# A change to a kernel

A Trainium2 kernel in raw Bass. Each change is traced through the code before it is run; then its result is given, and at the end why.

## The inputs

From the reference program:

~~~python
D_MODEL = 1024
BATCH = 1
SEQ = 512
DEPTH = 2
DEC_BATCH = 8
DEC_SEQ = 1
PAST_LEN = 4096
PAGE_SIZE = 128
N_EVEN = (DEPTH + 1) // 2
N_ODD = DEPTH // 2
CHUNK = 64
CONV_W = 4
EPS = 1e-6
DN_HEADS = 4
DN_DK = 128
DN_DV = 128
DN_QK = DN_HEADS * DN_DK
DN_V = DN_HEADS * DN_DV
DN_CONV_DIM = 2 * DN_QK + DN_V
SSM_HEADS = 8
SSM_P = 64
SSM_INNER = SSM_HEADS * SSM_P
SSM_GROUPS = 2
SSM_N = 128
SSM_CONV_DIM = SSM_INNER + 2 * SSM_GROUPS * SSM_N
MIX_EVEN = DN_V + SSM_INNER
IN_EVEN = DN_CONV_DIM + 2 * DN_HEADS + DN_V + SSM_INNER + SSM_CONV_DIM + SSM_HEADS
GLA_HEADS = 4
GLA_DK = 128
GLA_DV = 256
GLA_K = GLA_HEADS * GLA_DK
GLA_V = GLA_HEADS * GLA_DV
GLA_LR = 16
GLA_NORMALIZER = 16.0
IN_ODD = 2 * GLA_K + 2 * GLA_V + GLA_LR
PEER_HEADS = 8
PEER_DQ = 256
PEER_NKEYS = 128
PEER_TOPK = 16
PEER_N = PEER_NKEYS * PEER_NKEYS
PEER_BLOCK = 256
kernel_name = "hybrid_gdn_ssd_gla_peer_step"
~~~

The reference program's inputs, by name, type and shape:

~~~text
x_prompt: float32 [1, 512, 1024]
x_sample: float32 [8, 1, 1024]
state_dn_conv: float32 [1, 8, 3, 1536]
state_dn: float32 [1, 8, 4, 128, 128]
state_ssm_conv: float32 [1, 8, 3, 1024]
state_ssm: float32 [1, 8, 8, 64, 128]
state_gla: float32 [1, 8, 4, 128, 256]
ln_mix: float32 [2, 1024]
ln_ffn: float32 [2, 1024]
ln_final: float32 [1024]
w_in_even: float32 [1, 1024, 3600]
w_out_even: float32 [1, 1024, 1024]
dn_conv_w: float32 [1, 4, 1536]
dn_a_log: float32 [1, 4]
dn_dt_bias: float32 [1, 4]
dn_norm_w: float32 [1, 128]
ssm_conv_w: float32 [1, 4, 1024]
ssm_conv_b: float32 [1, 1024]
ssm_a_log: float32 [1, 8]
ssm_dt_bias: float32 [1, 8]
ssm_d: float32 [1, 8]
ssm_norm_w: float32 [1, 512]
w_in_odd: float32 [1, 1024, 3088]
gla_w_gate2: float32 [1, 16, 512]
gla_b_gate: float32 [1, 512]
gla_norm_w: float32 [1, 256]
w_out_odd: float32 [1, 1024, 1024]
peer_w_q: float32 [2, 1024, 2048]
peer_keys1: float32 [2, 8, 128, 128]
peer_keys2: float32 [2, 8, 128, 128]
peer_u: float32 [2, 16384, 1024]
peer_v: float32 [2, 16384, 1024]
~~~

## The kernel

This version passes the check below. Parts that the changes do not touch are left out, as marked.

~~~python
import concourse.bass as bass
from concourse import mybir
from contextlib import ExitStack
P = 128
D = 1024
KD = D // P
NP_TOK = 512
NS_TOK = 8
T = NP_TOK + NS_TOK
TH = T // 2
GROUPS = NP_TOK // P
EPS = 1e-6
NKEY = 128
TOPK = 16
PH = 8
TILE = 104
# ... lines 17 to 22 stand in the diff
WSLOTS = 4
GEMMS = [("even_in", 28), ("even_out", 8), ("query0", 16), ("odd_in", 24), ("odd_out", 8), ("query1", 16)]
BLOCKS = dict(GEMMS)
BASE = {name: sum(b for _, b in GEMMS[:k]) for k, (name, _) in enumerate(GEMMS)}
NBLOCKS = sum(BLOCKS.values())
# ... lines 28 to 35 left out
def build_program(nc, io):
# ... lines 37 to 40 left out
    X = mybir.AxisListType.X
    ds = bass.ds
    with ExitStack() as ctx:
# ... lines 44 to 46 left out
        def sem(name):
            if name not in sems:
                sems[name] = ctx.enter_context(nc.semaphore(name))
            return sems[name]
        xT = sb("xT", [P, KD, T])
        h_at = nc.sbuf_base
        hT = sb("hT", [P, KD, T])
# ... lines 54 to 68 left out
        arena = sb("arena", [P, ARENA])
        assert nc.sbuf_base == arena_at + 4 * ARENA
        ps = ctx.enter_context(nc.psum_tensor("ps", [P, 8, 512], f32))
        ident = masks[:, IDENT, :]
# ... lines 73 to 83 left out
            def take(self, *shape, dt=f32):
                n = 1
                for x in shape:
                    n *= x
                words = n // 2 if dt == f16 else n
                v = arena[:, self.at:self.at + words]
                self.at += words
                assert self.at <= self.end, (self.at, self.end)
                if dt != f32:
                    v = v.bitcast(dt)
                if len(shape) == 2:
                    v = v.rearrange("p (a b) -> p a b", a=shape[0])
                if len(shape) == 3:
                    v = v.rearrange("p (a b c) -> p a b c", a=shape[0], b=shape[1])
                return v
# ... lines 99 to 170 left out
        ulo = Region(pr.at).take_r("u_lo", 2, JG * KD, P)
        uring = pr.take(2, JG * KD, P)
# ... lines 173 to 176 left out
        stage = [pr.take(NKEY, TILE) for _ in range(2)]
        h0 = pr.at
        hot_i = pr.take(3, GT, NKEY)
        hot_j = pr.take(3, GT, NKEY)
# ... lines 181 to 184 left out
        ex = Region(r0 + NKEY * TILE, h0)
        hhi = ex.take_r("h_hi", KD, T)
        uhi = ex.take_r("u_hi", 2, JG * KD, P)
        vlo = Region(ex.at).take_r("v_lo", 2, JG, D)
        vring = ex.take(2, JG, D)
        ex = Region(r0, r0 + NKEY * TILE)
        vhi = ex.take_r("v_hi", 2, JG, D)
        gring = ex.take(2, NT * JG, TILE).rearrange("p s (n j) t -> p s n j t", j=JG)
        ex = Region(h0)
        alo = Region(ex.at).take_r("a_lo", 2, JG, T)
        hlo = at_byte("h_lo", h_at, KD, T)
        aring = ex.take(2, JG, T)
        ahi = ex.take_r("a_hi", 2, JG, T)
        tk = Region(r0)
        query = tk.take(2 * PH, T)
        score = tk.take(2 * PH, NKEY)
        cand = tk.take(PH, TOPK * TOPK)
        eq = tk.take(PH * TOPK, TOPK)
        topv = tk.take(2 * PH, TOPK)
        topi = tk.take(2 * PH, TOPK, dt=u32)
        topf = tk.take(2 * PH, TOPK)
        keys = tk.take(2 * PH, NKEY)
        bests = tk.take(PH, TOPK)
# ... lines 208 to 214 stand in the diff
        @block.sync
        def _(sp):
            n = 0
            for dst, src in ((masks[:, :, :], io["masks"]), (xT[:, :, :], io["xT"]), (ln[:, :, :], io["ln"]),
                             (conv_w[:, :, :], io["conv_w"]), (conv_b[:, :], io["conv_b"]),
                             (small_w[:, :, :], io["small_w"]), (glr_w[:, :, :], io["glr_w"]),
                             (head_w[:, :], io["head_w"]), (gate2[:, :], io["gate2"]),
                             (small_b[:, :], io["small_b"].to_broadcast([P, 16])),
                             (a_log[:, :], io["a_log"].to_broadcast([P, 12]))):
                sp.dma_start(dst, src).then_inc(sem("params"), 16)
                n += 1
            assert n == NLOADS
            def load_block(i, u, base):
                sp.dma_start(wring[:, u, :, :].rearrange("p k c -> p (k c)"),
                             io["weights"][ds(WSLOTS * i + (base + u), 1)].rearrange("a p c -> (a p) c"))\
                    .then_inc(sem(f"w_loaded{u}"), 16)
            def stream(name):
                base = BASE[name]
                if base == 0:
                    for u in range(WSLOTS):
                        load_block(0, u, 0)
                with sp.Fori(int(base == 0), BLOCKS[name] // WSLOTS) as i:
                    for u in range(WSLOTS):
# ... lines 238 to 247 stand in the diff
                def store_gates(n, slot):
                    sp.wait_ge(sem("gate_free"), n * GS + (L * NT * GS + GS + 3))
                    sp.dma_start(io["gates"][:, ds(n, 1)].rearrange("p a j t -> p (a j t)"),
                                 stage[slot].rearrange("p j t -> p (j t)")).then_inc(sem(f"stored{slot}"), 16)
# ... lines 252 to 277 stand in the diff
            experts(0)
            stream("odd_in")
            stream("odd_out")
# ... lines 281 to 283 left out
        def _(pool):
            pool.iota(iota[:, :], pattern=[[1, NKEY]], base=0, channel_multiplier=0,
                      allow_small_or_imprecise_dtypes=True).then_inc(sem("iota_ready"), 1)
            pool.dma_start(buf_c, io["conv_buf"]).then_inc(sem("buf_loaded"), 16)
            pool.wait_ge(sem("conv_done"), 21)
            pool.dma_start(io["o_conv_s"], new_c).then_inc(sem("stored"), 16)
            pool.dma_start(io["o_conv_p"], tail_c).then_inc(sem("stored"), 16)
            with pool.Fori(0, GROUPS) as g:
# ... lines 292 to 296 left out
            pool.dma_start(io["o_dn"][:, 0, :], s_dn.rearrange("p h d -> p (h d)")).then_inc(sem("stored"), 16)
            pool.dma_start(io["o_ssm"][:, 0, :], s_ssm).then_inc(sem("stored"), 16)
            pool.dma_start(sm_dn.rearrange("p a d -> p (a d)"), io["s_dn"]).then_inc(sem("even_states"), 16)
            pool.dma_start(sm_ssm.rearrange("p a d -> p (a d)"), io["s_ssm"]).then_inc(sem("even_states"), 16)
            pool.wait_ge(sem("even_sample"), 1)
            pool.dma_start(io["o_dn"][:, 1:9, :], sm_dn.rearrange("p (b h) d -> p b (h d)", b=NS_TOK))\
                .then_inc(sem("even_stored"), 16)
            pool.dma_start(io["o_ssm"][:, 1:9, :], sm_ssm).then_inc(sem("even_stored"), 16)
# ... lines 305 to 310 stand in the diff
                    pool.tensor_tensor(hot, hot, gT[:, ds(n * GT, GT)].rearrange("p (t a) -> p t a", a=1)
                                       .to_broadcast([P, GT, NKEY]), ALU.mult).then_inc(sem("hot_j_ready"), 1)
                with pool.Fori(0, NT) as n:
                    with pool.Fori(0, GS // GTURN) as i:
# ... lines 315 to 325 stand in the diff
            pool.dma_start(sm_gla.rearrange("p a d -> p (a d)"), io["s_gla"]).then_inc(sem("odd_states"), 16)
            pool.wait_ge(sem("odd_group"), GROUPS + 1)
            pool.dma_start(io["o_gla"][:, 0, :], s_gla.rearrange("p h d -> p (h d)")).then_inc(sem("odd_stored"), 16)
            pool.wait_ge(sem("odd_sample"), 1)
            pool.dma_start(io["o_gla"][:, 1:9, :], sm_gla.rearrange("p (b h) d -> p b (h d)", b=NS_TOK))\
# ... lines 331 to 333 left out
            pool.dma_start(io["o_y"], hT[:, :, :]).then_inc(sem("stored"), 16)
# ... lines 335 to 338 left out
        def _(pe):
            def mm(out, lhsT, rhs, start=True, stop=True):
                return pe.matmul(out, lhsT, rhs, start=start, stop=stop)
            def norm(k):
                pe.wait_ge(sem("squares_ready"), k + 1)
                for h in range(2):
                    for c in range(KD):
                        last = mm(ps[:, h, 0:TH], ones, nsq[:, c, h * TH:(h + 1) * TH], c == 0, c == KD - 1)
                last.then_inc(sem("ssq_ready"), 1)
            def gemm(name):
                base = BASE[name]
                with pe.Fori(0, BLOCKS[name] // WSLOTS) as i:
                    for u in range(WSLOTS):
                        pe.wait_ge(sem(f"w_loaded{u}"), i * 16 + 16 * (base // WSLOTS + 1))
                        pe.wait_ge(sem("gemm_free"), WSLOTS * i + (base + u + 1))
# ... lines 354 to 358 left out
            def root_sums(count, nblocks, per):
                pe.wait_ge(sem("sq4_ready"), count)
# ... lines 361 to 371 left out
            pe.wait_ge(sem("gemm_free"), BASE["even_out"] + 2)
# ... lines 373 to 461 left out
            for b in range(NS_TOK):
                for h in range(4):
                    last = mm(ps[:, b, h * P:(h + 1) * P], sm_r[:, h, b:b + 1].to_broadcast([P, P]), ident)
# ... lines 465 to 472 left out
            for b in range(NS_TOK):
                for k in range(4):
                    last = mm(ps[:, b, k * P:(k + 1) * P], sm_xd[:, k, b:b + 1].to_broadcast([P, P]), ident)
# ... lines 476 to 483 left out
            root_sums(4, 4, 2)
            pe.wait_ge(sem("mix_ready"), 1)
            gemm("even_out")
# ... lines 487 to 506 stand in the diff
                pe.wait_ge(sem("hot_j_ready"), k)
                pe.wait_ge(sem("gate_free"), k)
                for t in range(GT):
# ... lines 510 to 512 left out
            def experts(L):
                with pe.Fori(0, NT) as n:
                    with pe.Fori(0, GS // GTURN) as i:
# ... lines 516 to 518 left out
                def product(bank, w, w_hi, x, x_hi, first, final):
                    for h in range(2):
                        cols = slice(h * TH, (h + 1) * TH)
                        mm(ps[:, bank + h, 0:TH], w_hi, x[:, cols], first, False)
                        mm(ps[:, bank + h, 0:TH], w_hi, x_hi[:, cols], False, False)
                    for h in range(2):
                        cols = slice(h * TH, (h + 1) * TH)
# ... lines 526 to 565 stand in the diff
            pe.wait_ge(sem("h_ready"), 3)
            gemm("odd_in")
            pe.wait_ge(sem("gemm_free"), BASE["odd_out"] + 2)
            for h in range(2):
                for c in range(KD):
                    last = mm(ps[0:16, h, 0:TH], glr_w[:, c, :], hT[:, c, h * TH:(h + 1) * TH], c == 0, c == KD - 1)
# ... lines 572 to 579 left out
            with pe.Fori(0, GROUPS) as g:
# ... lines 581 to 586 left out
                for b in range(8):
                    last = pe.transpose(ps[:, 2 + b // 4, (b % 4) * P:(b % 4 + 1) * P], o_sl[:, 8 + b, :], ident)
# ... lines 589 to 592 left out
                for h in range(4):
                    last = pe.transpose(ps[:, 4, h * P:(h + 1) * P], kc[:, h, :], ident)
# ... lines 595 to 636 left out
        def _(act):
            def f(out, in_, func, **k):
                return act.activation(out, in_, func, **k)
# ... lines 640 to 645 left out
            def copies(name, dst):
                base = BASE[name]
                with act.Fori(0, BLOCKS[name] // WSLOTS) as i:
                    for u in range(WSLOTS):
                        act.wait_ge(sem("gemm_done"), WSLOTS * i + (base + u + 1))
                        f(dst[:, ds(WSLOTS * i + u, 1), :].rearrange("p a (b t) -> p (a b) t", b=2),
                          both(2 * (u % 2)), ACT.Copy).then_inc(sem("gemm_free"), 1)
# ... lines 653 to 658 stand in the diff
            norm(0)
            copies("even_in", proj)
            act.wait_ge(sem("gates_abs"), 1)
            f(g_abs, g_abs, ACT.Exp, scale=-1.0).then_inc(sem("act_gates"), 1)
            act.wait_ge(sem("act_gates"), 1)
            f(g_abs, g_abs, ACT.Ln, bias=eps[:, 2:3]).then_inc(sem("act_gates"), 1)
            f(neg_a, a_log[:, :], ACT.Exp).then_inc(sem("act_gates"), 1)
# ... lines 666 to 670 left out
            for r in range(2):
# ... lines 672 to 675 left out
                f(sq4.rearrange("p a (b t) -> p (a b) t", b=2), ps[:, :, 0:TH], ACT.Sqrt,
                  scale=(float(P), 1.0)[r], bias=eps[:, 1 - r:2 - r]).then_inc(sem("roots4_ready"), 1)
            with act.Fori(0, GROUPS) as g:
# ... lines 679 to 681 left out
                f(w_sl, conv[:, :, ds(g * P, P)], ACT.Copy).then_inc(sem("w_cut"), 1)
                at("dec_ready")
                f(dec, dec, ACT.Exp).then_inc(sem("dec_exp"), 1)
                f(egc, gct, ACT.Exp)
                f(erow, ps[:, 0:3, :].rearrange("p b (h i) -> p (b h) i", h=4), ACT.Exp).then_inc(sem("erow_ready"), 1)
                for l in range(1, LEVELS):
                    at("vt_mm", LEVELS - 1, l)
                    f(vt, bank4(6), ACT.Copy).then_inc(sem("vt_ready"), 1)
                at("wt_mm")
                f(wt, bank4(5), ACT.Copy, scale=-1.0).then_inc(sem("wt_ready"), 1)
                at("vn_mm")
                f(vn, bank4(6), ACT.Copy).then_inc(sem("vn_ready"), 1)
            act.wait_ge(sem("even_group"), GROUPS + 1)
            f(sm_val[0:NS_TOK, 0:12], g12[0:NS_TOK, 4, :], ACT.Exp).then_inc(sem("sm_exp"), 1)
            act.wait_ge(sem("even_sample"), 1)
            f(sq4, hT[:, 0:4, :], ACT.Square).then_inc(sem("sq4_ready"), 1)
            act.wait_ge(sem("sums4_ready"), 3)
            f(sq4.rearrange("p a (b t) -> p (a b) t", b=2), ps[:, :, 0:TH], ACT.Sqrt,
              scale=1.0 / P, bias=eps[:, 0:1]).then_inc(sem("roots4_ready"), 1)
            act.wait_ge(sem("ssm_gated"), 1)
            f(sq4, hT[:, 4:8, :], ACT.Square).then_inc(sem("sq4_ready"), 1)
            act.wait_ge(sem("sums4_ready"), 4)
            f(sq4[:, 0:2, :].rearrange("p a (b t) -> p (a b) t", b=2), ps[:, 0:4, 0:TH], ACT.Sqrt,
              scale=1.0 / 256, bias=eps[:, 0:1]).then_inc(sem("roots4_ready"), 1)
# ... lines 706 to 720 stand in the diff
                      ps[:, 2 * pair(s):2 * pair(s) + 2, :].rearrange("p b (t j) -> p j b t", j=NKEY), ACT.Copy)\
                        .then_inc(sem("gate_free"), 1)
                def tile(n, slot, stored):
                    act.wait_ge(sem(f"stored{slot}"), stored)
                    with act.Fori(0, GS // GTURN) as i:
                        for s in range(GTURN):
                            step(n, slot, GTURN * i + s, s)
                    step(n, slot, GS - 1, GTURN)
                with act.Fori(0, NT // 2) as i:
                    tile(2 * i, 0, 16 * i + 16 * (L * (NT // 2 + 1) + 1))
# ... lines 731 to 753 stand in the diff
                cut_u(0, 0)
                cut_u(1, 0)
                gelu(0, 0)
# ... lines 757 to 768 stand in the diff
            norm(2)
            copies("odd_in", oproj)
            act.wait_ge(sem("glr_mm"), 1)
            f(split(glrT[0:16]), both(0, 16), ACT.Copy).then_inc(sem("glr_ready"), 1)
            act.wait_ge(sem("gk_abs"), 1)
            f(gk2, gk2, ACT.Exp, scale=-1.0).then_inc(sem("act_gk"), 1)
            f(sm_a2, sm_a2, ACT.Exp, scale=-1.0).then_inc(sem("act_gk"), 1)
# ... lines 776 to 779 left out
            f(sm_a, sm_a, ACT.Exp, scale=1.0 / 16).then_inc(sem("sm_alpha"), 1)
            f(oproj[:, 16:24, :], oproj[:, 16:24, :], ACT.Silu).then_inc(sem("gates_silu"), 1)
            with act.Fori(0, GROUPS) as g:
# ... lines 783 to 785 left out
                f(gk_sl, gk[:, ds(g, 1), :].rearrange("p a b -> p (a b)"), ACT.Copy)
                f(o_sl, oproj[:, 0:16, ds(g * P, P)], ACT.Copy).then_inc(sem("odd_cut"), 1)
                at("v_mm")
                f(vtok, ps[:, 2:4, :].rearrange("p b (v i) -> p (b v) i", v=4), ACT.Copy).then_inc(sem("vtok_ready"), 1)
                at("dm_ready")
                f(e_q, dm, ACT.Exp)
                f(e_k, dm, ACT.Exp, scale=-1.0)
                f(e_b, bt, ACT.Exp)
                f(dl, dl, ACT.Exp).then_inc(sem("exps_ready"), 1)
            act.wait_ge(sem("odd_sample"), 1)
            f(o_sq, hT[:, :, :], ACT.Square).then_inc(sem("sq4_ready"), 1)
            act.wait_ge(sem("sums4_ready"), 5)
            f(o_r.rearrange("p a (b t) -> p (a b) t", b=2), ps[:, :, 0:TH], ACT.Sqrt,
# ... lines 799 to 803 left out
        def _(dve):
            tt, stt, tsc, cp = dve.tensor_tensor, dve.scalar_tensor_tensor, dve.tensor_scalar, dve.tensor_copy
            SUB, ADD, MUL = ALU.subtract, ALU.add, ALU.mult
            def signal(name):
                dve.drain()
                dve.sem_inc(sem(name), 1)
# ... lines 810 to 816 left out
            def residual(name):
                base = BASE[name]
                with dve.Fori(0, BLOCKS[name] // WSLOTS) as i:
                    for u in range(WSLOTS):
                        dve.wait_ge(sem("gemm_done"), WSLOTS * i + (base + u + 1))
                        x = xT[:, ds(WSLOTS * i + u, 1), :].rearrange("p a (b t) -> p (a b) t", b=2)
                        tt(x, both(2 * (u % 2)), x, ADD).then_inc(sem("gemm_free"), 1)
# ... lines 824 to 830 left out
            with dve.Fori(0, 20) as n:
                dve.wait_ge(sem("gemm_free"), n + 3)
# ... lines 833 to 842 left out
                dve.sem_inc(sem("conv_done"), 1)
# ... lines 844 to 885 left out
            with dve.Fori(0, GROUPS) as g:
# ... lines 887 to 916 left out
                tt(pmat, mask4(IDENT), pmat, SUB).then_inc(sem("p0_ready"), 1)
# ... lines 918 to 955 left out
                dve.sem_inc(sem("even_group"), 1)
# ... lines 957 to 1018 left out
            def top16(L, n, src, vals, idx, count):
                for k in range(count):
                    dve.max(vals(k)[:, 0:8], src(k))
                dve.drain()
                for k in range(count):
                    dve.max_index(idx(k)[:, 0:8], vals(k)[:, 0:8], src(k))
                dve.drain()
                for k in range(count):
                    dve.match_replace(out=src(k), in_to_replace=vals(k)[:, 0:8], in_values=src(k), imm_value=-3e38)
                dve.drain()
                for k in range(count):
                    dve.max(vals(k)[:, 8:16], src(k))
                dve.drain()
                for k in range(count):
                    dve.max_index(idx(k)[:, 8:16], vals(k)[:, 8:16], src(k))
                dve.drain()
            def peer(L):
                norm(2 * L + 1)
                R = slice(0, TILE)
                dve.wait_ge(sem("iota_ready"), 1)
                dve.wait_ge(sem("keys_loaded"), 16 * (L + 1))
                signal("topk_free")
                with dve.Fori(0, NT) as n:
                    dve.wait_ge(sem("score_ready"), n + (L * NT + 1))
                    cp(iota16, iota[:, 0:TOPK])
                    top16(L, n, lambda k: score[R, k, :], lambda k: topv[R, k, :], lambda k: topi[R, k, :], 2 * PH)
                    dve.sem_inc(sem("topk_free"), 1)
                    cp(topf[R], topi[R])
                    for h in range(PH):
                        tt(cand[R, h, :].rearrange("p (a b) -> p a b", a=TOPK),
                           topv[R, 2 * h, :].rearrange("p (a b) -> p a b", b=1).to_broadcast([TILE, TOPK, TOPK]),
# ... lines 1050 to 1064 stand in the diff
                        cp(posf[R], posu[R])
                        dve.drain()
                        tt(eq[R], posf[R].rearrange("p h (k a) -> p (h k) a", a=1).to_broadcast([TILE, PH * TOPK, TOPK]),
                           iota16[R].rearrange("p (k a) -> p k a", k=1).to_broadcast([TILE, PH * TOPK, TOPK]), ALU.is_equal)
                        dve.drain()
                        for h in range(PH):
                            e = eq[R, h * TOPK:(h + 1) * TOPK, :]
                            tt(e, e, topf[R, 2 * h + side:2 * h + side + 1, :].to_broadcast([TILE, TOPK, TOPK]), MUL)
# ... lines 1073 to 1078 stand in the diff
                    cp(idx1T[:, cols], ps[:, 4, 0:TILE])
                    cp(idx2T[:, cols], ps[:, 4, TILE:2 * TILE])
                    cp(gT[:, cols], ps[:, 4, 2 * TILE:3 * TILE])
                    dve.drain()
                def step(n, s):
                    dve.wait_ge(sem("gate_mm"), n + (L * NT * GS + 1))
                    at = ds(n * GT, GT)
                    def hot(idx):
                        return (iota[:, :].rearrange("p (a i) -> p a i", a=1).to_broadcast([P, GT, NKEY]),
                                idx[:, at].rearrange("p (t a) -> p t a", a=1).to_broadcast([P, GT, NKEY]), ALU.is_equal)
                    tt(hot_j[:, hot_slot(s)], *hot(idx2T)).then_inc(sem("hot_eq_ready"), 1)
                    tt(hot_i[:, hot_slot(s)], *hot(idx1T)).then_inc(sem("hot_i_ready"), 1)
                with dve.Fori(0, NT) as n:
                    with dve.Fori(0, GS // GTURN) as i:
# ... lines 1093 to 1102 stand in the diff
                    dve.wait_ge(sem("ahi_ready"), m * (2 * JG) + (slot * JG + L * NKEY + j + 1))
                    tt(alo[:, slot, j, :], aring[:, slot, j, :], ahi[:, slot, j, :].bitcast(f32), SUB).then_inc(sem("act_ready"), 1)
# ... lines 1105 to 1118 stand in the diff
                        if nxt is not None and c < JG:
                            rest_a(nxt, nxt_m, c)
                        if new_m is not None and JG <= c < JG + UCUT:
                            rest_u(slot, new_m, c - JG)
                    dve.drain()
                dve.wait_ge(sem("hhi_ready"), L + 1)
                tt(hlo[:, :, :], hT[:, :, :], hhi[:, :, :].bitcast(f32), SUB).then_inc(sem("h_split"), 1)
                for slot in range(2):
                    for k in range(UCUT):
                        rest_u(slot, 0, k)
# ... lines 1129 to 1138 stand in the diff
            peer(0)
            norm(2)
            dve.wait_ge(sem("odd_loads"), 16)
            dve.wait_ge(sem("gk_sample_mm"), 1)
            tt(gk, ps[:, 4:8, :], gbias.rearrange("p (a c) -> p a c", a=1).to_broadcast([P, GROUPS, 512]), ADD)
            tt(sm_a, ps[:, 2, 0:32].rearrange("p (h b) -> p h b", h=4),
               head_w[:, 11:15].rearrange("p (h b) -> p h b", b=1).to_broadcast([P, 4, NS_TOK]), ADD)
# ... lines 1146 to 1152 left out
            tt(sm_a, sm_a, sm_a2, SUB).then_inc(sem("sm_gk"), 1)
            tt(gk, gk, gk2, SUB)
# ... lines 1155 to 1158 left out
            dve.sem_inc(sem("s_ready"), 1)
# ... lines 1160 to 1162 left out
            with dve.Fori(0, GROUPS) as g:
# ... lines 1164 to 1170 left out
                tt(chunks(dl), b16[:, :, GC - 1:GC].to_broadcast([P, 16, GC]), b16, SUB).then_inc(sem("dm_ready"), 1)
# ... lines 1172 to 1193 left out
                dve.sem_inc(sem("odd_group"), 1)
# ... lines 1195 to 1210 left out
            dve.sem_inc(sem("gla_states_new"), 1)
# ... lines 1212 to 1226 left out
INPUTS = dict(
# ... lines 1228 to 1232 left out
OUTPUTS = dict(
# ... lines 1234 to 1243 left out
    return np.ascontiguousarray(np.stack(m, axis=1).astype(np.float32))
def kernel(**inp):
# ... lines 1246 to 1248 left out
    A = {k: np.asarray(v) for k, v in inp.items()}
# ... lines 1250 to 1254 left out
    def cols(v):
        return v.reshape(-1, P).T
    we, wo = A["w_in_even"][0], A["w_in_odd"][0]
    qkv, a_in, b_in, gate, z, xbc, dt_in = np.split(we, [1536, 1540, 1544, 2056, 2568, 3592], axis=1)
# ... lines 1259 to 1261 left out
    keys = [np.stack([A["peer_keys1"][l], A["peer_keys2"][l]], axis=1).reshape(16, NKEY, P).transpose(2, 0, 1)
            for l in range(2)]
    conv_buf = np.concatenate([A["state_dn_conv"][0], A["state_ssm_conv"][0]], axis=2)
    ins = dict(
# ... lines 1266 to 1271 left out
        small_w=rows(np.concatenate([a_in, dt_in, b_in], axis=1)),
        glr_w=rows(glr),
        head_w=np.concatenate([cols(A["dn_norm_w"][0]), cols(A["ssm_norm_w"][0]),
                               cols(np.repeat(A["ssm_d"][0], 64)), cols(A["gla_norm_w"][0]),
                               cols(A["gla_b_gate"][0]), zero((P, 1), np.float32)], axis=1),
# ... lines 1277 to 1284 left out
        keys0=keys[0], keys1=keys[1],
        weights=np.concatenate([blocks(np.concatenate([qkv, xbc, gate, z], axis=1)), blocks(A["w_out_even"][0]),
                                blocks(A["peer_w_q"][0]), blocks(np.concatenate([qk, v_in, og], axis=1)),
                                blocks(A["w_out_odd"][0]), blocks(A["peer_w_q"][1])], axis=0),
    )
    for l in range(2):
        u = A["peer_u"][l].reshape(NKEY, NG, JG, KD, P)
        ins[f"u{l}"] = u.transpose(1, 4, 2, 3, 0).reshape(NG, P, JG * D)
        v = A["peer_v"][l].reshape(NKEY, NG, JG, D)
        ins[f"v{l}"] = v.transpose(1, 0, 2, 3).reshape(NG, P, JG * D)
# ... lines 1295 to 1297 left out
    io = {k: nc.dram_tensor("in_" + k, s, f32, kind="ExternalInput").ap() for k, s in INPUTS.items()}
    for k, s in INPUTS.items():
        assert ins[k].shape == s and ins[k].dtype == np.float32, (k, ins[k].shape, s)
    io.update({k: nc.dram_tensor("out_" + k, s, f32, kind="ExternalOutput").ap() for k, s in OUTPUTS.items()})
# ... lines 1302 to 1307 stand in the diff
    tail = r["out_o_conv_p"].transpose(1, 2, 0).reshape(1, 1, 3, 2560)
    new = r["out_o_conv_s"].transpose(3, 1, 2, 0).reshape(1, NS_TOK, 3, 2560)
    dn = r["out_o_dn"].reshape(P, 9, 4, P).transpose(1, 2, 0, 3)[None]
# ... lines 1311 to 1315 left out
~~~

## The check

Each version is built for the chip and then run in the instruction-level simulator with its race detector on. The run must end, and the outputs must be finite and agree with the reference within bounds. A version can fail by a data race, a semaphore race, a deadlock, NaN or inf, wrong values, a read of memory that it has not written, or a refusal by the build. The simulator fills memory that was never written with NaN and refuses most reads of bytes that still belong to an earlier tile.

## Change 1, to the kernel above

~~~diff
--- before.py
+++ after.py
@@ -17,6 +17,10 @@
 NT = T // TILE
 JG = 2
 NG = NKEY // JG
+AT = 4
+AG = AT * NT
+NN = NG - AG
+VSLOT = (0, 2, 1, 3)
 GT = 8
 GS = TILE // GT
 GTURN = 6
@@ -208,7 +212,11 @@
         bestj = tk.take(PH, TOPK, dt=u32)
         posu = tk.take(PH, TOPK, dt=u32)
         posf = tk.take(PH, TOPK)
+        diff = tk.take(PH, TOPK)
+        query_tile = tk.take(2 * PH, TILE)
         res = tk.take(3, P)
+        ahead = tk.take(2, JG, T)
+        assert tk.at <= h0
         ssum = tk.take(PH)
         iota16 = tk.take(TOPK)
         block = ctx.enter_context(nc.Block())
@@ -238,10 +246,12 @@
                         sp.wait_ge(sem("gemm_done"), WSLOTS * i + (base + u - WSLOTS + 1))
                         load_block(i, u, base)
             def experts(L):
-                def load(what, ring, slot, g):
+                def load(what, ring, slot, g, place=None):
                     sp.dma_start(ring[:, slot].rearrange("p a b -> p (a b)"),
                                  io[what][L][ds(g, 1)].rearrange("a p c -> (a p) c"))\
-                        .then_inc(sem(f"{what}_loaded{slot}"), 16)
+                        .then_inc(sem(f"{what}_loaded{slot if place is None else place}"), 16)
+                def load_v(place, g):
+                    load("v", vring if place < 2 else uring, place % 2, g, place)
                 def load_gates(slot, g):
                     sp.dma_start(gring[:, slot],
                                  io["gates"][:, :, ds(g * JG, JG), :]).then_inc(sem(f"g_loaded{slot}"), 16)
@@ -252,26 +262,52 @@
                 sp.wait_ge(sem("h_ready"), 2 * L + 2)
                 for slot in range(2):
                     load("u", uring, slot, slot)
+                with sp.Fori(0, AG // 2) as m:
+                    for slot in range(2):
+                        sp.wait_ge(sem("pre_done"), m * (2 * JG) + (JG * (slot + 1) + L * NKEY))
+                        load("u", uring, slot, 2 * m + (slot + 2))
+                        sp.wait_ge(sem("half_free"), m * (4 * JG) + (2 * JG * (slot + 1) + 2 * L * AG * JG + 2))
+                        sp.dma_start(io["ahead"][ds(2 * m + slot, 1)].rearrange("a p c -> (a p) c"),
+                                     ahead[:, slot].rearrange("p j t -> p (j t)")).then_inc(sem(f"put{slot}"), 16)
                 with sp.Fori(0, NT // 2) as i:
                     store_gates(2 * i, 0)
                     store_gates(2 * i + 1, 1)
                 store_gates(NT - 1, 0)
                 sp.wait_ge(sem("stored1"), 16 * (NT // 2) * (L + 1) + 16)
                 for slot in range(2):
-                    load("v", vring, slot, slot)
+                    load_v(slot, AG + slot)
                 sp.wait_ge(sem("stored0"), 16 * (NT // 2 + 1) * (L + 1) + 16)
                 for slot in range(2):
-                    load_gates(slot, slot)
-                with sp.Fori(1, NG // 2) as m:
+                    load_gates(slot, AG + slot)
+                with sp.Fori(1, NN // 2) as m:
                     for slot in range(2):
-                        sp.wait_ge(sem("pre_done"), m * (2 * JG) + (JG * (slot - 1) + L * NKEY))
-                        load("u", uring, slot, 2 * m + slot)
+                        sp.wait_ge(sem("pre_done"), m * (2 * JG) + (JG * (slot - 1) + AG * JG + L * NKEY))
+                        load("u", uring, slot, 2 * m + (slot + AG))
                         sp.wait_ge(sem("gated"), m * (2 * JG) + (JG * (slot - 1) + L * NKEY))
-                        load_gates(slot, 2 * m + slot)
+                        load_gates(slot, 2 * m + (slot + AG))
                         sp.wait_ge(sem("y_done"), m * (2 * KD) + (KD * (slot - 1) + L * KD * NG))
-                        load("v", vring, slot, 2 * m + slot)
+                        load_v(slot, 2 * m + (slot + AG))
+                for slot in range(2):
+                    sp.wait_ge(sem(f"put{slot}"), 16 * (AG // 2) * (L + 1) + 16)
+                def load_ahead(slot, g, vs):
+                    sp.wait_ge(sem("gated"), g * JG + (L * NKEY + (NN - 1) * JG))
+                    load_gates(slot, g)
+                    sp.wait_ge(sem("y_done"), g * KD + (L * KD * NG + (NN - 1) * KD))
+                    sp.dma_start(aring[:, slot].rearrange("p j t -> p (j t)"),
+                                 io["ahead"][ds(g, 1)].rearrange("a p c -> (a p) c"))\
+                        .then_inc(sem(f"a_loaded{slot}"), 16)
+                    for k, place in vs:
+                        load_v(place, g + k)
+                load_ahead(0, 0, ((0, VSLOT[0]), (1, VSLOT[1])))
+                load_ahead(1, 1, ((1, VSLOT[2]), (2, VSLOT[3])))
+                with sp.Fori(0, AG // 4 - 1) as m:
+                    for k in range(4):
+                        load_ahead(k % 2, 4 * m + (k + 2), ((2, VSLOT[k]),))
+                for k in range(2):
+                    load_ahead(k, AG - 2 + k, ())
             for slot in range(2):
                 sp.sem_inc(sem(f"stored{slot}"), 16)
+                sp.sem_inc(sem(f"put{slot}"), 16)
             stream("even_in")
             stream("even_out")
             stream("query0")
@@ -305,6 +341,10 @@
             def peer(L):
                 pool.wait_ge(sem("h_ready"), 2 * L + 2)
                 pool.dma_start(keys, io["keys"][L]).then_inc(sem("keys_loaded"), 16)
+                pool.wait_ge(sem("gemm_free"), BASE[f"query{L}"] + BLOCKS[f"query{L}"] + 2)
+                with pool.Fori(0, NT) as n:
+                    pool.wait_ge(sem("score_mm"), n + (L * NT + 1))
+                    pool.tensor_copy(query_tile, query[:, :, ds(n * TILE, TILE)]).then_inc(sem("query_ready"), 1)
                 def step(n, s):
                     pool.wait_ge(sem("hot_eq_ready"), n + (L * NT * GS + 1))
                     hot = hot_j[:, hot_slot(s)]
@@ -315,11 +355,18 @@
                         for s in range(GTURN):
                             step(n * GS + i * GTURN + s, s)
                     step(n * GS + (GS - 1), GTURN)
-                with pool.Fori(0, NG // 2) as m:
+                def rest_v(place, t):
+                    pool.wait_ge(sem("vhi_ready"), t + (L * NG + 1))
+                    hi, lo, full = (uhi, ulo, uring) if place >= 2 else (vhi, vlo, vring)
+                    k = place % 2
+                    pool.tensor_tensor(lo[:, k], full[:, k], hi[:, k].bitcast(f32),
+                                       ALU.subtract).then_inc(sem("v_ready"), 1)
+                with pool.Fori(0, NN // 2) as m:
                     for slot in range(2):
-                        pool.wait_ge(sem("vhi_ready"), 2 * m + (L * NG + slot + 1))
-                        pool.tensor_tensor(vlo[:, slot], vring[:, slot], vhi[:, slot].bitcast(f32),
-                                           ALU.subtract).then_inc(sem("v_ready"), 1)
+                        rest_v(slot, 2 * m + slot)
+                with pool.Fori(0, AG // 4) as m:
+                    for k in range(4):
+                        rest_v(VSLOT[k], 4 * m + (k + NN))
             peer(0)
             pool.wait_ge(sem("h_ready"), 3)
             pool.dma_start(gbias, io["gbias"].to_broadcast([P, 512])).then_inc(sem("odd_loads"), 16)
@@ -487,20 +534,36 @@
             def retrieval(L):
                 pe.wait_ge(sem("gemm_free"), BASE[f"query{L}"] + BLOCKS[f"query{L}"] + 2)
                 pe.wait_ge(sem("keys_loaded"), 16 * (L + 1))
-                for n in range(NT):
-                    pe.wait_ge(sem("score_free"), L * NT + n + 1)
+                def scores(n):
+                    pe.wait_ge(sem("query_ready"), n + (L * NT + 1))
+                    pe.wait_ge(sem("score_free"), n + (L * NT + 1))
                     for k in range(2 * PH):
                         last = mm(ps[0:TILE, k // 4, (k % 4) * P:(k % 4 + 1) * P],
-                                  query[:, k, n * TILE:(n + 1) * TILE], keys[:, k, :])
+                                  query_tile[:, k, :], keys[:, k, :])
                     last.then_inc(sem("score_mm"), 1)
-                    if n:
-                        chosen(L, n - 1)
-                chosen(L, NT - 1)
-            def chosen(L, n):
-                pe.wait_ge(sem("chosen"), L * NT + n + 1)
-                for k in range(3):
-                    last = pe.transpose(ps[:, 4, k * TILE:(k + 1) * TILE], res[0:TILE, k, :], ident[0:TILE, 0:TILE])
-                last.then_inc(sem("chosen_mm"), 1)
+                def pre_ahead(slot, m):
+                    pe.wait_ge(sem(f"u_loaded{slot}"), 16 * m + 16 * (L * NG // 2 + 1))
+                    for j in range(JG):
+                        for h in range(2):
+                            pe.wait_ge(sem("half_free"), m * (4 * JG) + (2 * JG * slot + 2 * L * AG * JG + 2 * j + h + 1))
+                            for c in range(KD):
+                                last = mm(ps[:, 5 + h, 0:TH], uring[:, slot, j * KD + c, :],
+                                          hT[:, c, h * TH:(h + 1) * TH], c == 0, c == KD - 1)
+                            last.then_inc(sem("half_done"), 1)
+                        pe.sem_inc(sem("pre_done"), 1)
+                def tile(n):
+                    for k in range(AT):
+                        pre_ahead(k % 2, n * (AT // 2) + k // 2)
+                    pe.wait_ge(sem("chosen"), n + (L * NT + 1))
+                    for k in range(3):
+                        last = pe.transpose(ps[:, 4, k * TILE:(k + 1) * TILE], res[0:TILE, k, :], ident[0:TILE, 0:TILE])
+                    last.then_inc(sem("chosen_mm"), 1)
+                scores(0)
+                with pe.Fori(0, NT - 1) as n:
+                    scores(n + 1)
+                    tile(n)
+                tile(NT - 1)
+                pe.wait_ge(sem("half_free"), 2 * (L + 1) * AG * JG + 2)
             def step(n, s, L):
                 k = n + (L * NT * GS + 1)
                 pe.wait_ge(sem("hot_i_ready"), k)
@@ -526,40 +589,47 @@
                         last = mm(ps[:, bank + h, 0:TH], w, x_hi[:, cols], False, final)
                     return last
                 def pre(slot, m):
-                    pe.wait_ge(sem("u_ready"), 2 * m + (L * NG + slot + 1))
+                    pe.wait_ge(sem("u_ready"), 2 * m + (L * NN + slot + 1))
                     for j in range(JG):
-                        pe.wait_ge(sem("pre_free"), m * (2 * JG) + (slot * JG + L * NKEY + j + 1))
+                        pe.wait_ge(sem("pre_free"), m * (2 * JG) + (slot * JG + L * NN * JG + j + 1))
                         for c in range(KD):
                             last = product(2 * j, ulo[:, slot, j * KD + c, :], uhi[:, slot, j * KD + c, :],
                                            hlo[:, c, :], hhi[:, c, :], c == 0, c == KD - 1)
                         last.then_inc(sem("pre_done"), 1)
-                def out(slot, m):
-                    pe.wait_ge(sem("v_ready"), 2 * m + (L * NG + slot + 1))
-                    pe.wait_ge(sem("act_ready"), m * (2 * JG) + (slot * JG + L * NKEY + JG))
+                def out(slot, t, place):
+                    pe.wait_ge(sem("v_ready"), t + (L * NG + 1))
+                    pe.wait_ge(sem("act_ready"), t * JG + (L * NKEY + JG))
                     for c in range(KD):
-                        pe.wait_ge(sem("y_free"), m * (2 * KD) + (slot * KD + L * KD * NG + c + 1))
-                        cols = slice(c * P, (c + 1) * P)
+                        pe.wait_ge(sem("y_free"), t * KD + (L * KD * NG + c + 1))
                         for j in range(JG):
-                            last = product(4 + 2 * (c % 2), vlo[:, slot, j, cols], vhi[:, slot, j, cols],
-                                           alo[:, slot, j, :], ahi[:, slot, j, :], j == 0, j == JG - 1)
+                            if place < 2:
+                                lo, hi = (v[:, place, j, c * P:(c + 1) * P] for v in (vlo, vhi))
+                            else:
+                                lo, hi = (v[:, place - 2, j * KD + c, :] for v in (ulo, uhi))
+                            last = product(4 + 2 * (c % 2), lo, hi, alo[:, slot, j, :], ahi[:, slot, j, :],
+                                           j == 0, j == JG - 1)
                         last.then_inc(sem("y_done"), 1)
                 pe.wait_ge(sem("gate_free"), (L + 1) * NT * GS + 3)
                 pe.wait_ge(sem("h_split"), L + 1)
                 pre(0, 0)
-                with pe.Fori(0, NG // 2 - 1) as m:
+                with pe.Fori(0, NN // 2 - 1) as m:
                     pre(1, m)
-                    out(0, m)
+                    out(0, 2 * m, 0)
                     pre(0, m + 1)
-                    out(1, m)
-                pre(1, NG // 2 - 1)
-                out(0, NG // 2 - 1)
-                out(1, NG // 2 - 1)
+                    out(1, 2 * m + 1, 1)
+                pre(1, NN // 2 - 1)
+                out(0, NN - 2, 0)
+                out(1, NN - 1, 1)
+                with pe.Fori(0, AG // 4) as m:
+                    for k in range(4):
+                        out(k % 2, 4 * m + (k + NN), VSLOT[k])
             def peer(L):
                 norm(2 * L + 1)
                 pe.wait_ge(sem("h_ready"), 2 * L + 2)
                 gemm(f"query{L}")
                 retrieval(L)
                 experts(L)
+            pe.sem_inc(sem("score_mm"), 1)
             pe.sem_inc(sem("gate_mm"), 2)
             peer(0)
             norm(2)
@@ -653,6 +723,7 @@
             act.wait_ge(sem("params"), 16 * NLOADS)
             act.wait_ge(sem("eps_ready"), 1)
             act.sem_inc(sem("gemm_free"), 2)
+            act.sem_inc(sem("half_free"), 2)
             act.sem_inc(sem("gate_free"), 3)
             act.sem_inc(sem("pre_free"), 2)
             act.sem_inc(sem("score_free"), 1)
@@ -706,15 +777,35 @@
             def peer(L):
                 norm(2 * L + 1)
                 copies(f"query{L}", query)
-                with act.Fori(0, NT) as n:
-                    act.wait_ge(sem("score_mm"), n + (L * NT + 1))
+                def scores(n):
+                    act.wait_ge(sem("score_mm"), n + (L * NT + 2))
                     act.wait_ge(sem("topk_free"), n + (L * NT + 1))
                     f(score[0:TILE].rearrange("p (b k) i -> p b (k i)", b=4), ps[0:TILE, 0:4, :], ACT.Copy)\
                         .then_inc(sem("score_ready"), 1)
                     act.wait_ge(sem("score_ready"), n + (L * NT + 1))
                     act.sem_inc(sem("score_free"), 1)
+                def best(n):
                     act.wait_ge(sem("best_diff"), n + (L * NT + 1))
-                    f(bests[0:TILE], posf[0:TILE], ACT.Exp).then_inc(sem("best_exp"), 1)
+                    f(diff[0:TILE], diff[0:TILE], ACT.Exp).then_inc(sem("best_exp"), 1)
+                def gelu_ahead(slot, m):
+                    act.wait_ge(sem(f"put{slot}"), 16 * m + 16 * (L * AG // 2 + 1))
+                    for k in range(2 * JG):
+                        act.wait_ge(sem("half_done"), m * (4 * JG) + (2 * JG * slot + 2 * L * AG * JG + k + 1))
+                        f(ahead[:, slot, k // 2, (k % 2) * TH:(k % 2 + 1) * TH], ps[:, 5 + k % 2, 0:TH],
+                          ACT.Gelu_apprx_tanh).then_inc(sem("half_free"), 1)
+                def tile_ahead(n, more=True):
+                    for k in range(AT):
+                        gelu_ahead(k % 2, n * (AT // 2) + k // 2)
+                        if k == 1 and more:
+                            scores(n + 1)
+                        if k == 2:
+                            best(n)
+                scores(0)
+                with act.Fori(0, NT - 1) as n:
+                    tile_ahead(n)
+                tile_ahead(NT - 1, False)
+                for slot in range(2):
+                    act.wait_ge(sem(f"put{slot}"), 16 * (AG // 2) * (L + 1) + 16)
                 def step(tile, slot, k, s):
                     act.wait_ge(sem("gate_mm"), tile * GS + k + (L * NT * GS + 3))
                     f(stage[slot][:, :, ds(k * GT, GT)].rearrange("p j (b t) -> p j b t", b=2),
@@ -731,23 +822,25 @@
                     tile(2 * i + 1, 1, 16 * i + 16 * (L * (NT // 2) + 1))
                 tile(NT - 1, 0, 16 * (NT // 2) + 16 * (L * (NT // 2 + 1) + 1))
                 def cut_u(slot, m):
-                    act.wait_ge(sem(f"u_loaded{slot}"), 16 * m + 16 * (L * NG // 2 + 1))
+                    act.wait_ge(sem(f"u_loaded{slot}"), 16 * m + 16 * (L * NG // 2 + AG // 2 + 1))
                     f(uhi[:, slot], uring[:, slot], ACT.Copy).then_inc(sem("uhi_ready"), 1)
-                def cut_v(slot, m):
-                    act.wait_ge(sem(f"v_loaded{slot}"), 16 * m + 16 * (L * NG // 2 + 1))
-                    f(vhi[:, slot], vring[:, slot], ACT.Copy).then_inc(sem("vhi_ready"), 1)
+                def cut_v(place, count):
+                    before = L * (NN // 2 + AG // 4 if place < 2 else AG // 4)
+                    act.wait_ge(sem(f"v_loaded{place}"), 16 * count + 16 * (before + 1))
+                    hi, full = (uhi, uring) if place >= 2 else (vhi, vring)
+                    f(hi[:, place % 2], full[:, place % 2], ACT.Copy).then_inc(sem("vhi_ready"), 1)
                 def gelu(slot, m):
                     for j in range(JG):
-                        act.wait_ge(sem("pre_done"), m * (2 * JG) + (slot * JG + L * NKEY + j + 1))
+                        act.wait_ge(sem("pre_done"), m * (2 * JG) + (slot * JG + AG * JG + L * NKEY + j + 1))
                         f(split(aring[:, slot, j, :]), both(2 * j), ACT.Gelu_apprx_tanh).then_inc(sem("pre_free"), 1)
-                def cut_a(slot, m):
+                def cut_a(slot, t):
                     for j in range(JG):
-                        act.wait_ge(sem("gated"), m * (2 * JG) + (slot * JG + L * NKEY + j + 1))
+                        act.wait_ge(sem("gated"), t * JG + (L * NKEY + j + 1))
                         f(ahi[:, slot, j, :], aring[:, slot, j, :], ACT.Copy).then_inc(sem("ahi_ready"), 1)
                 def group(slot, m):
                     act.wait_ge(sem("y_free"), m * (2 * KD) + (slot * KD + (L * NG - 1) * KD + 2))
                     gelu(slot, m)
-                    cut_a(slot, m)
+                    cut_a(slot, 2 * m + slot)
                     cut_v(slot, m)
                 act.wait_ge(sem("stored1"), 16 * (NT // 2) * (L + 1) + 16)
                 f(hhi[:, :, :], hT[:, :, :], ACT.Copy).then_inc(sem("hhi_ready"), 1)
@@ -757,12 +850,24 @@
                 act.wait_ge(sem("stored0"), 16 * (NT // 2 + 1) * (L + 1) + 16)
                 cut_a(0, 0)
                 cut_v(0, 0)
-                with act.Fori(0, NG // 2 - 1) as m:
+                with act.Fori(0, NN // 2 - 1) as m:
                     group(1, m)
                     cut_u(0, m + 1)
                     group(0, m + 1)
                     cut_u(1, m + 1)
-                group(1, NG // 2 - 1)
+                group(1, NN // 2 - 1)
+                def v_count(place, m):
+                    return m + (NN // 2 if place < 2 else 0)
+                cut_v(VSLOT[0], v_count(VSLOT[0], 0))
+                with act.Fori(0, AG // 4 - 1) as m:
+                    for k in range(4):
+                        cut_a(k % 2, 4 * m + (k + NN))
+                        after = VSLOT[(k + 1) % 4]
+                        cut_v(after, v_count(after, m + (k + 1) // 4))
+                for k in range(4):
+                    cut_a(k % 2, NG - 4 + k)
+                    if k < 3:
+                        cut_v(VSLOT[k + 1], v_count(VSLOT[k + 1], AG // 4 - 1))
             act.wait_ge(sem("even_stored"), 32)
             act.wait_ge(sem("stored"), 64)
             peer(0)
@@ -1050,15 +1155,8 @@
                            topv[R, 2 * h + 1, :].rearrange("p (a b) -> p a b", a=1).to_broadcast([TILE, TOPK, TOPK]), ADD)
                     dve.drain()
                     top16(L, n, lambda k: cand[R, k, :], lambda k: bests[R, k, :], lambda k: bestj[R, k, :], PH)
-                    tt(posf[R], bests[R], bests[R, :, 0:1].to_broadcast([TILE, PH, TOPK]), SUB)\
+                    tt(diff[R], bests[R], bests[R, :, 0:1].to_broadcast([TILE, PH, TOPK]), SUB)\
                         .then_inc(sem("best_diff"), 1)
-                    dve.wait_ge(sem("best_exp"), n + (L * NT + 1))
-                    dve.reduce_sum(ssum[R], bests[R], axis=X)
-                    dve.drain()
-                    dve.reciprocal(ssum[R], ssum[R])
-                    dve.drain()
-                    tt(res[R, 2, :].rearrange("p (h k) -> p h k", h=PH), bests[R],
-                       ssum[R].rearrange("p (h a) -> p h a", a=1).to_broadcast([TILE, PH, TOPK]), MUL)
                     for side, (op, by) in enumerate(((ALU.logical_shift_right, 4), (ALU.bitwise_and, 15))):
                         tsc(posu[R], bestj[R], by, None, op)
                         dve.drain()
@@ -1073,6 +1171,14 @@
                         dve.drain()
                         dve.reduce_sum(res[R, side, :], eq[R], axis=X)
                         dve.drain()
+                    dve.wait_ge(sem("best_exp"), n + (L * NT + 1))
+                    dve.reduce_sum(ssum[R], diff[R], axis=X)
+                    dve.drain()
+                    dve.reciprocal(ssum[R], ssum[R])
+                    dve.drain()
+                    tt(res[R, 2, :].rearrange("p (h k) -> p h k", h=PH), diff[R],
+                       ssum[R].rearrange("p (h a) -> p h a", a=1).to_broadcast([TILE, PH, TOPK]), MUL)
+                    dve.drain()
                     dve.sem_inc(sem("chosen"), 1)
                     dve.wait_ge(sem("chosen_mm"), n + (L * NT + 1))
                     cols = ds(n * TILE, TILE)
@@ -1093,10 +1199,13 @@
                         for s in range(GTURN):
                             step(n * GS + i * GTURN + s, s)
                     step(n * GS + (GS - 1), GTURN)
-                def gate(slot, m):
+                def gate(slot, m, ahead=False):
                     dve.wait_ge(sem(f"g_loaded{slot}"), 16 * m + 16 * (L * NG // 2 + 1))
+                    if ahead:
+                        dve.wait_ge(sem(f"a_loaded{slot}"), 16 * m + 16 * ((L * AG - NN) // 2 + 1))
                     for j in range(JG):
-                        dve.wait_ge(sem("pre_free"), m * (2 * JG) + (slot * JG + L * NKEY + j + 3))
+                        if not ahead:
+                            dve.wait_ge(sem("pre_free"), m * (2 * JG) + (slot * JG + L * NN * JG + j + 3))
                         a = aring[:, slot, j, :].rearrange("p (n t) -> p n t", n=NT)
                         tt(a, a, gring[:, slot, :, j, :], MUL).then_inc(sem("gated"), 1)
                 def rest_a(slot, m, j):
@@ -1105,14 +1214,14 @@
                 UCUT = 4
                 def rest_u(slot, m, k):
                     if k == 0:
-                        dve.wait_ge(sem("uhi_ready"), 2 * m + (L * NG + slot + 1))
+                        dve.wait_ge(sem("uhi_ready"), 2 * m + (L * NN + slot + 1))
                     blocks = slice(k * JG * KD // UCUT, (k + 1) * JG * KD // UCUT)
                     last = tt(ulo[:, slot, blocks, :], uring[:, slot, blocks, :], uhi[:, slot, blocks, :].bitcast(f32), SUB)
                     if k == UCUT - 1:
                         last.then_inc(sem("u_ready"), 1)
-                def turn(slot, m, nxt=None, nxt_m=None, new_m=None):
+                def turn(slot, m, nxt=None, nxt_m=None, new_m=None, ahead=False):
                     if nxt is not None:
-                        gate(nxt, nxt_m)
+                        gate(nxt, nxt_m, ahead)
                     for c in range(KD):
                         dve.wait_ge(sem("y_done"), m * (2 * KD) + (slot * KD + L * KD * NG + c + 1))
                         tt(split(xT[:, c, :]), both(4 + 2 * (c % 2)), split(xT[:, c, :]), ADD).then_inc(sem("y_free"), 1)
@@ -1129,10 +1238,15 @@
                 gate(0, 0)
                 for j in range(JG):
                     rest_a(0, 0, j)
-                with dve.Fori(0, NG // 2 - 1) as m:
+                with dve.Fori(0, NN // 2 - 1) as m:
                     turn(0, m, 1, m, m + 1)
                     turn(1, m, 0, m + 1, m + 1)
-                turn(0, NG // 2 - 1, 1, NG // 2 - 1)
+                turn(0, NN // 2 - 1, 1, NN // 2 - 1)
+                turn(1, NN // 2 - 1, 0, NN // 2, ahead=True)
+                with dve.Fori(NN // 2, NG // 2 - 1) as m:
+                    turn(0, m, 1, m, ahead=True)
+                    turn(1, m, 0, m + 1, ahead=True)
+                turn(0, NG // 2 - 1, 1, NG // 2 - 1, ahead=True)
                 turn(1, NG // 2 - 1)
                 signal("x_ready")
             dve.sem_inc(sem("y_free"), 2)
@@ -1302,6 +1416,7 @@
     for k in ("keys", "u", "v"):
         io[k] = [io[f"{k}0"], io[f"{k}1"]]
     io["gates"] = nc.dram_tensor("gates", (P, NT, NKEY, TILE), f32, kind="Internal").ap()
+    io["ahead"] = nc.dram_tensor("ahead", (AG, P, JG * T), f32, kind="Internal").ap()
     build_program(nc, io)
     r = run_bass_kernel_spmd(nc, [{"in_" + k: v for k, v in ins.items()}], core_ids=[0]).results[0]
     y = r["out_o_y"].transpose(2, 1, 0).reshape(T, D)
~~~

### Trace

1. Hunks in order.
- Constants: AT=4, AG=20, NN=44, VSLOT=(0,2,1,3).
- SBUF: `diff`, `query_tile`, `ahead` in the `tk` region.
- sp: `load`/`load_v` places; a new loop reloading `uring` and storing `ahead` (`pre_done`, `half_free`, `put0/1`); shifted loads; `load_ahead` (`a_loaded`); initial `put` +16.
- pool: `query_tile` copies (`score_mm`, `query_ready`); `rest_v` over four places.
- pe: `scores`, `pre_ahead` (banks 5, 6; `half_free`, `half_done`, `pre_done`), `tile`; `out` by t and place; one initial `score_mm`.
- act: initial `half_free` +2; `gelu_ahead`, `scores`, `best`; shifted counts; tail of `cut_a`/`cut_v`.
- dve: `diff` replaces `posf`/`bests` for the exp; softmax moved after the index work; `gate(..., ahead)`.
- DRAM: internal `ahead` (20, 128, 1040).

2. Space. In words from r0: query 8320; score, cand, eq 6144; topv, topi, topf 768; keys 2048; bests to posf 512; diff 128; query_tile 1664; res 384; ahead 2080. The sum is 22048. The two `stage` buffers alone take 26624 words before h0, and `ex = Region(r0 + NKEY * TILE, h0)`, whose takes must end by h0, puts r0 at least 25664 words below h0. `assert tk.at <= h0` therefore holds. `ahead` lies under the stages, which act first writes after `act.wait_ge(sem(f"put{slot}"), 16 * (AG // 2) * (L + 1) + 16)`. That closes the overlap.

3. Score pipeline. `score_mm` starts at 1. Pool copies tile 0 at `score_mm` ≥ 1, tile 1 at ≥ 2 (after scores(0)), tile 4 at ≥ 5. For L=1 the first wait is 6, after all five matmul sets. PE waits `query_ready` 1..5, and act waits `n + (L * NT + 2)` = 2 for tile 0. The pool operands are fp32 in SBUF, which is legal. `query` is complete by pool's `gemm_free` wait. Counts close.

4. Half banks. Half k waits `half_free` ≥ k+1 against an initial 2, so it needs gelu k-2 finished, the one that read the same bank. k=0 and k=1 pass at once; k=79 waits 80; the final wait is 2*40+2=82. Chosen transposes use bank 4 and scores banks 0-3, so there is no collision with 5 and 6. `ahead` slot 0 at m=0 passes on `put0`=16; m=9 waits 160, meaning nine stores. The store waits `half_free` ≥ 8m+4(slot+1)+2, all four gelus of the slot. This closes.

5. Reload of `uring` in the new loop. sp does `sp.wait_ge(sem("pre_done"), m * (2 * JG) + (JG * (slot + 1) + L * NKEY))` then `load("u", uring, slot, 2 * m + (slot + 2))`. At m=0, slot 0 the wait is 2. Who makes `pre_done` 2? In `pre_ahead`, for j=0 and j=1, the last matmul of each half does `last.then_inc(sem("half_done"), 1)`, and after both halves comes `pe.sem_inc(sem("pre_done"), 1)`, a separate instruction.

6. Is that increment ordered after the matmuls? The Trainium skill's PSUM page says a semaphore op is a sequencer instruction. The sequencer waits only until earlier instructions are dispatched, so the increment can fire with the matmul in flight unless a drain or a covering wait stands before it; the page puts a completion signal on the matmul or on a drain. No drain and no wait stands between the j=1, h=1 matmuls and the increment. The last wait before it, `half_free` ≥ 4 for half 3, proves only that half 1 was read by act. Halves 2 and 3, which read `uring[:, 0, 8..15, :]`, may both be in flight.

7. Does another path order sp behind them? Completion travels by `half_done`, act's gelu and `half_free`, but sp's `half_free` wait ≥ 6 stands after the load, so it protects only the `ahead` store. `u_loaded` is sp's own output. `put` follows these matmuls only through the store behind that wait, after the load, and `h_ready` does not follow them. At m=0, slot 0 the DMA writing group 2 over `uring[:, 0]` is unordered with PE's reads of group 0, j=1. The middle trip m=5, slot 1 waits 24 and is released the same way; m=9, slot 1 waits 40 likewise. The suspicion stands: a data race in SBUF, in every trip.

8. Comparison inside the code. `signal` does `dve.drain()` before `dve.sem_inc`; act waits `score_ready` before `act.sem_inc(sem("score_free"), 1)`; and `pre` puts `pre_done` on the matmul itself. Only `pre_ahead` lacks such a fence.

9. Loads and counts. `u_loaded` per slot: 1 + 10 + 21 = 32 = NG/2. `cut_u` m=0 waits for the 11th, groups 20 and 21. `pre_done` per layer is 40 + 88 = 128 = NKEY, and `gelu` adds AG*JG=40. `pre_free` steps 88 per layer, matching `L * NN * JG`. `g_loaded` is 22 + 10 = 32 per slot.

10. Ahead phase. `out` of t raises `y_done` to 8(t+1). `load_ahead(0, 0)` waits 344, t=42 done; `load_ahead(1, 1)` waits 352, t=43 done. In general group g loads when t-2 is finished. Could `gate(t)`, placed before the adds of t-1, deadlock? It needs only t-2, already added by dve, so no. In the loop, `load_v(VSLOT[k], g+2)` replaces group g-2 in the same place, finished. V places 0 and 1 receive 22+5 loads, 2 and 3 receive 5, matching `before`. `a_loaded` at m=22, L=0 is 352-336=16; at m=31 it is 160.

11. High and low parts. `cut_v` into place 2 writes `uhi[:, 0]` after a load that waited on `y_done` of t=42. PE's pre of slot 0's last group, and with it the reads of `ulo`/`uhi`, precedes that out. `cut_a` in the tail waits `gated`, which follows `a_loaded`, which follows out of t-2, so `ahi` is free. DRAM `ahead` is read only after both `put` totals. These close.

12. Softmax. `tt(diff...)` increments `best_diff`, act exponentiates in place, and dve waits `best_exp` before `reduce_sum`; a drain precedes `chosen`. On act, `best(n)` stands after the third gelu. PE issues those pre-ahead groups before waiting on `chosen`, so there is no cycle.

13. Weighing. Counts, space and the tail hold. The one fault is the bare `pe.sem_inc(sem("pre_done"), 1)`, which releases a DMA over `uring` while matmuls may still read it. It is missing an ordering on every schedule and is met in the first trip of layer 0. The forecast is a data race on `uring`. Some doubt remains over whether the detector treats a PE semaphore instruction as following its matmuls.

Verdict before the run: it fails with a data race (chance of passing: 20 in 100).

### Result

The version failed with a data race.

~~~text
RaceCondition: Single-core race (core 0)
WRITE(arena) without proper synchronization with prior op READ(arena) which is PE instruction #1774, but this WRITE is only synchronized with PE instructions through #1765. The current op is SDMA packets on HWDGE queue of SP (qSPDynamicHW) engines 0,1,2,3,4,5,6,7,8,9,10,11,12,13,14,15 (#65 on engine 0).
Prior Instruction I-2223 :  PE Matmult wait:S[half_free]>=R[PE_tmp_2220] out=[dt.float32@ps_set+3072:[[4096, 128], [1, 260]]] in=[dt.float32@hT_set+260:[[4160, 128], [1, 260]], dt.float32@arena_set+1024:[[38224, 128], [1, 128]]] start_tensor_calc=True stop_tensor_calc=False tile_size=(128, 128) tile_position=(0, 0) 
Current Instruction I-239 :  SP DMACopy out=[dt.float32@arena_set:[[38224, 128], [1, 2048]], R64[SP_bcreg0_lo:SP_bcreg0_hi]] in=[dt.float32@in_u0_set:R[SP_tmp_237][[2048, 128], [1, 2048]], R64[SP_bcreg0_lo:SP_bcreg0_hi]] queue=qSPDynamicHW mode=Copy oob_is_err=True cce_op=AluOpType.bypass single_packet=False ant_dge_precooked=True  update:S[u_loaded0]+=16
~~~

## Trying a fix

Steps 5 to 7 found this fault: the unordered write I-239 is the reload of `uring` slot 0, and the prior read I-2223 is a `pre_ahead` matmul into bank 6. The reload can wait on a count that the matmuls raise on completion; `half_done` already is one, four per group.

~~~diff
--- before.py
+++ after.py
@@ -265,5 +265,5 @@
                 with sp.Fori(0, AG // 2) as m:
                     for slot in range(2):
-                        sp.wait_ge(sem("pre_done"), m * (2 * JG) + (JG * (slot + 1) + L * NKEY))
+                        sp.wait_ge(sem("half_done"), m * (4 * JG) + (2 * JG * (slot + 1) + 2 * L * AG * JG))
                         load("u", uring, slot, 2 * m + (slot + 2))
                         sp.wait_ge(sem("half_free"), m * (4 * JG) + (2 * JG * (slot + 1) + 2 * L * AG * JG + 2))
~~~

`half_done` rises on the last matmul of each half. The wait is 4 for group 0, 8 for group 1 and 80 for group 19, with 80 more in layer 1, so every reader of the slot has finished. The bare `pre_done` increments now serve only the offset `AG * JG` of later waits, which end on counted matmuls of `pre`. No cycle appears. The remaining risk is a second race in the tail or the overlapped regions that the first one hid. Chance of passing: 77 in 100.

The patched version failed with a data race.

~~~text
RaceCondition: Single-core race (core 0)
WRITE(arena) without proper synchronization with prior op READ(arena) which is DVE instruction #2544, but this WRITE is only synchronized with DVE instructions through #2478.
Prior Instruction I-9989 : DVE MaxIndex out=[dt.uint32@arena_set+19864:[[38224, 104], [1, 8]]] in=[dt.float32@arena_set+19608:[[38224, 104], [1, 8]], dt.float32@arena_set+13456:[[38224, 104], [1, 128]]] 
Current Instruction I-7809 : ACT Activation wait:S[topk_free]>=R[Activation_tmp_7806] out=[dt.float32@arena_set+13456:[[38224, 104], [1, 2048]]] in=[dt.float32@ps_set:[[4096, 104], [1, 2048]], 0, 1, 0] func=ActivationFunctionType.Copy  update:S[score_ready]++1
~~~

### A second try, on top of the first

The first fault is gone; one that it hid shows. In the second layer the ACT copy I-7809 overwrites `score` while the DVE MaxIndex I-9989, of the second half of `top16`, has yet to read it. `peer` calls `signal("topk_free")` once per layer and then adds one per tile, so a layer raises the count by NT+1 = 6, while the wait steps by NT = 5. With L=1, `scores(1)` waits for 7, which that layer's own `signal` supplies; tile 0's `top16` makes 8. The old loop reached the next copy only after `best_diff`, which hid the short count; change 1 puts `scores(n + 1)` before `best(n)`. The repair can count the extra signal in the wait itself, since layer 0 stays the same.

~~~diff
--- before.py
+++ after.py
@@ -780,5 +780,5 @@
                 def scores(n):
                     act.wait_ge(sem("score_mm"), n + (L * NT + 2))
-                    act.wait_ge(sem("topk_free"), n + (L * NT + 1))
+                    act.wait_ge(sem("topk_free"), n + (L * (NT + 1) + 1))
                     f(score[0:TILE].rearrange("p (b k) i -> p b (k i)", b=4), ps[0:TILE, 0:4, :], ACT.Copy)\
                         .then_inc(sem("score_ready"), 1)
~~~

For L=1 the waits become 7 to 11. The signal makes 7 and tiles 0 to 3 make 8 to 11, so each copy follows the `top16` that read the old scores. The `topk_free` wait of `scores(0)` needs only the signal, which comes after the norm and the keys, so no cycle forms. The other counters recounted for L=1, namely `put`, `half_free`, `score_mm`, `a_loaded` and `v_loaded`, agree. A later fault in the second layer's tail remains possible. Chance of passing: 86 in 100.

The patched version passed the check.

The runs confirm both repairs in the simulator; the patched version was not run on a chip. The patch cures both faults and gives up no part of the change. The second try's "has yet to read it" overstates: the message calls the read a prior op and reports only missing order. For the first fault, moving sp's `half_free` wait ahead of the reload would also serve; for the second, one `signal("topk_free")` ahead of both `peer` calls.

## Why change 1 failed

The rule that decides the first fault is on the Trainium skill's PSUM page: an increment on a sequencer instruction, with no drain or covering wait between it and the matmul, is not a completion signal, while one attached to the matmul is. Before the change, sp reloaded `uring` on counts that `pre` raises from its matmuls.

The second rule is that a wait's per-layer base must include every increment a layer makes, an opening signal too, unless another wait gives the order. Before the change the `best_diff` wait between two copies gave the missing order.

By the same page a chip is exposed too: the DMA is released while matmuls may still be reading. Whether bytes would actually change was not run.

The trace in hindsight. The forecast was right. Step 6 decided it, and step 7 named the buffer, slot 0 of `uring` read at j=1; the first message confirms that, holds the trip only in a register, and settles step 13's doubt about how the detector treats a PE semaphore instruction.

Step 3 is false at "Counts close": it passes over `topk_free`, whose base falls one short in layer 1. The run of the first try showed the race on `score`, and the patched version passed with that base corrected. Step 13's "Counts, space and the tail hold" is false for the same count, and its "The one fault" is false likewise: there were two.

Step 2 rested on r0, whose definition is left out.

To carry over. When a change lets a DMA or another engine refill a buffer that matmuls read, check that the awaited increment is attached to the last matmul or to a drain after it, or that another wait gives the order; a bare PE `sem_inc` does not. When a wait is moved ahead of another, recount its per-layer base, including any opening signal.
